# A change to a kernel

A Trainium2 kernel in Tile for eight cores. Each change is traced through the code before it is run; then its result is given, and at the end why.

## The inputs

From the reference program:

~~~python
D_MODEL = 1024
BATCH = 1
SEQ = 1024
DEPTH = 1
N_META = 16
GRID_W = 64
HEAD_DIM = 128
N_Q_HEADS = 8
N_KV_HEADS = 2
Q_GROUP = N_Q_HEADS // N_KV_HEADS
Q_WIDTH = N_Q_HEADS * HEAD_DIM
KV_WIDTH = N_KV_HEADS * HEAD_DIM
RNN_WIDTH = D_MODEL
RNN_BLOCKS = 8
RNN_BLOCK = RNN_WIDTH // RNN_BLOCKS
CONV_W = 4
CONV_PAD_L = CONV_W // 2
CONV_PAD_R = CONV_W - 1 - CONV_PAD_L
RG_C = 8.0
ROPE_THETA = 10000.0
ROPE_AXIS_DIM = HEAD_DIM // 2
ROPE_PAIRS = ROPE_AXIS_DIM // 2
Q_BLOCK = 128
D_FF = ((8 * D_MODEL + 3 * 256 - 1) // (3 * 256)) * 256
IN_WIDTH = Q_WIDTH + 2 * KV_WIDTH + 2 * RNN_WIDTH + 2 * D_MODEL
EPS = 1e-6
kernel_name = 'hybrid_rglru_axial_gqa_encoder_block'
_drawn_inputs = setup_float32
def setup_float32(seed: int = 0) -> dict:
    key = jax.random.key(0)
    ks = jax.random.split(key, 20)
    f32 = jnp.float32
    def nrm(k, shape, fan_in):
        return jax.random.normal(k, shape, f32) * (fan_in ** -0.5)
    x = jax.random.normal(ks[0], (BATCH, SEQ, D_MODEL), f32)
    meta_tokens = jax.random.normal(ks[1], (N_META, D_MODEL), f32)
    norm1_g = 1.0 + 0.05 * jax.random.normal(ks[2], (DEPTH, D_MODEL), f32)
    w_in = nrm(ks[3], (DEPTH, D_MODEL, IN_WIDTH), D_MODEL)
    conv_w = nrm(ks[4], (DEPTH, CONV_W, RNN_WIDTH), CONV_W)
    conv_b = 0.02 * jax.random.normal(ks[5], (DEPTH, RNN_WIDTH), f32)
    rg_wa = nrm(ks[6], (DEPTH, 2, RNN_BLOCKS, RNN_BLOCK, RNN_BLOCK), RNN_BLOCK)
    rg_ba = 0.02 * jax.random.normal(ks[7], (DEPTH, 2, RNN_WIDTH), f32)
    rg_wx = nrm(ks[8], (DEPTH, 2, RNN_BLOCKS, RNN_BLOCK, RNN_BLOCK), RNN_BLOCK)
    rg_bx = 0.02 * jax.random.normal(ks[9], (DEPTH, 2, RNN_WIDTH), f32)
    a_c = jax.random.uniform(ks[10], (DEPTH, 2, RNN_WIDTH), f32, 0.9, 0.999)
    s = a_c ** (1.0 / RG_C)
    rg_lambda = jnp.log(s) - jnp.log1p(-s)
    q_norm_g = 1.0 + 0.05 * jax.random.normal(ks[11], (DEPTH, HEAD_DIM), f32)
    k_norm_g = 1.0 + 0.05 * jax.random.normal(ks[12], (DEPTH, HEAD_DIM), f32)
    w_out = nrm(ks[13], (DEPTH, D_MODEL, D_MODEL), D_MODEL)
    norm2_g = 1.0 + 0.05 * jax.random.normal(ks[14], (DEPTH, D_MODEL), f32)
    w_ffn_in = nrm(ks[15], (DEPTH, D_MODEL, 2 * D_FF), D_MODEL)
    w_ffn_out = nrm(ks[16], (DEPTH, D_FF, D_MODEL), D_FF)
    return {'x': x, 'meta_tokens': meta_tokens, 'norm1_g': norm1_g, 'w_in': w_in,
            'conv_w': conv_w, 'conv_b': conv_b, 'rg_wa': rg_wa, 'rg_ba': rg_ba,
            'rg_wx': rg_wx, 'rg_bx': rg_bx, 'rg_lambda': rg_lambda,
            'q_norm_g': q_norm_g, 'k_norm_g': k_norm_g, 'w_out': w_out,
            'norm2_g': norm2_g, 'w_ffn_in': w_ffn_in, 'w_ffn_out': w_ffn_out}
def setup_float32(seed=0):
    import zlib
    import numpy as np
    out = dict(_drawn_inputs(seed))
    spreads = {}
    factors = {'meta_tokens': 2.69, 'rg_ba': 41.979, 'rg_bx': 27.751, 'q_norm_g': 8.0, 'k_norm_g': 8.0}
    for name, (base, spread) in spreads.items():
        noise = np.random.default_rng([zlib.crc32(name.encode()), seed]).standard_normal(out[name].shape)
        drawn = base * np.exp(spread * noise) if base else spread * noise
        out[name] = __import__('jax').numpy.asarray(drawn.astype(out[name].dtype))
    for name, factor in factors.items():
        out[name] = (out[name] * factor).astype(out[name].dtype)
    return out
def setup_inputs():
    return {k: jnp.asarray(v).astype(jnp.bfloat16) for k, v in setup_float32(0).items()}
~~~

## The kernel

This version passes the check below. Parts that the changes do not touch are left out, as marked.

~~~python
# ... lines 1 to 3 stand in the diff
from concourse import mybir
F32 = mybir.dt.float32
BF = mybir.dt.bfloat16
AF = mybir.ActivationFunctionType
ALU = mybir.AluOpType
AX = mybir.AxisListType
EIGHT = ("core_a", "core_b", "hbm")
# ... lines 11 to 16 stand in the diff
        "x": (None, EIGHT, None),
        "conv_w": (None, None, EIGHT),
        "conv_b": (None, EIGHT),
        "rg_wa": (None, None, EIGHT, None, None),
# ... lines 21 to 25 left out
def _rope_tables():
# ... lines 27 to 32 left out
    rows = np.zeros((128, 2, 8, 32), f)
# ... lines 34 to 40 left out
    q = np.concatenate([rows.reshape(128, -1), cols.reshape(128, -1)], 1)
    return np.ascontiguousarray(own.transpose(1, 0, 2, 3, 4)), np.ascontiguousarray(q.astype(f))
def kernel(tc, ins, outs):
    nc = tc.nc
    V, A, G, PE, SP = nc.vector, nc.scalar, nc.gpsimd, nc.tensor, nc.sync
    out = outs[0]
    x = ins["x"][0]
    w_in = ins["w_in"][0]
# ... lines 49 to 55 stand in the diff
        d = SP.dma_start(out=dst, in_=src)
        if len(chain) >= 2:
            tc.add_manual_dep(d.ins, chain[-2].ins.name, SYNC, reason="weight stream depth")
        if after is not None:
            tc.add_manual_dep(d.ins, after.ins.name, SYNC, reason="behind the exchange")
        chain.append(d)
        return d
# ... lines 63 to 67 left out
    ):
        wfc = [wp.tile([128, 8, 2, 512 if c < 5 else 256], BF, name=f"wffi{c}") for c in range(6)]
        wout = wp.tile([128, 8, 1024], BF, name="wout")
        g2b = lp.tile([128, 1024], BF, name="g2b")
        xb = lp.tile([128, 1024], BF, name="xb")
        ident = lp.tile([128, 128], BF, name="ident")
        eps = lp.tile([128, 2], F32, name="eps")
        mixr = lp.tile([128, 8, 128], BF, name="mixr")
        st = lp.tile([128, 96], F32, name="st")
        def psS(name):
            return ps.tile([128, 1024], F32, name=name, tag="S", bufs=2)
        def psP(name):
            return ps.tile([128, 512], F32, name=name, tag="P", bufs=2)
        def psPT(name):
            return ps.tile([128, 1024], BF, name=name, tag="PT")
        def psO(name):
            return ps.tile([128, 512], F32, name=name, tag="O")
        with tc.sbuf_pool(name="ph1", bufs=1) as p1:
            xnT = p1.tile([128, 2, 8, 8, 64], BF, name="xnT")
# ... lines 87 to 94 stand in the diff
            diag = p1.tile([128, 4, 128], BF, name="diag")
            QT = p1.tile([128, 8, 128], BF, name="QT")
            qsc = p1.tile([128, 2, 8], F32, name="qsc")
            cv = p1.tile([128, 16], F32, name="cv")
            hb = p1.tile([128, 4], F32, name="hb")
            lt = p1.tile([128, 16], F32, name="lt")
            cc4 = p1.tile([128, 4], F32, name="cc4")
# ... lines 102 to 113 stand in the diff
            ropek = pA.tile([128, 1, 2, 2, 32], F32, name="ropek")
            ropeq = pA.tile([128, 576], F32, name="ropeq")
# ... lines 116 to 132 stand in the diff
            V.memset(xr[:, 0:2], 0.0)
            V.memset(xr[:, 1042:1044], 0.0)
# ... lines 135 to 142 stand in the diff
            G.dma_start(out=vec[7:9, :], in_=ins["rg_bx"][0])
            G.dma_start(out=vec[9:11, :], in_=ins["rg_lambda"][0])
            SPL = 576
            V.scalar_tensor_tensor(sqj[:, SPL:1024], xb[:, SPL:1024], 1.0 / 1024, xb[:, SPL:1024],
                                   ALU.mult, ALU.mult, accum_out=st[:, 1:2])
            V.tensor_scalar_add(st[:, 2:3], st[:, 1:2], EPS)
# ... lines 149 to 155 stand in the diff
            for h in range(2):
                V.scalar_tensor_tensor(xn[:, 512 * h:512 * h + 512], xb[:, 512 * h:512 * h + 512], st[:, 4:5],
# ... lines 158 to 163 stand in the diff
            for h in range(2):
                cc.remote_dma_broadcast_einops(xnT[:, h], xown[:, :, h], remote_sem=cc.sems[h],
# ... lines 166 to 177 stand in the diff
                PE.matmul(kvp[:], lhsT=xown[:, k].rearrange("p h t -> p (h t)"), rhs=wkv[:, k, :], start=(k == 0), stop=(k == 7))
            xmT = pA.tile([128, 8, 16], BF, name="xmT")
            mo = psO("pTm")
            tpm = mo[:, 0:64].bitcast(BF)
            for k in range(8):
                PE.transpose(tpm[:, 16 * k:16 * k + 16], xnm[:, 128 * k:128 * k + 128], ident[0:16, 0:16])
            tv = mo[:, 64:72].bitcast(BF)
            PE.transpose(tv[:, 0:11], vec[0:11, :], ident[0:11, 0:11])
# ... lines 186 to 194 left out
            kvm = psP("kvm")
# ... lines 196 to 200 left out
            for h in range(2):
                A.activation(sqj[:, 128 * h:128 * h + 128], kvp[:, 128 * h:128 * h + 128], AF.Square,
                             accum_out=st[:, 8 + h:9 + h])
# ... lines 204 to 222 left out
            for h in range(2):
                PE.transpose(tk[:, 128 * h:128 * h + 128], kn[:, h, :], ident[:])
            for h in range(2):
                V.tensor_copy(kvs[:, 4 * h:4 * h + 4, 0, :],
                              tk[:, 128 * h:128 * h + 128].unsqueeze(1).to_broadcast([128, 4, 128]))
            cc.remote_dma_broadcast_einops(kvg[:], kvs[:], remote_sem=cc.sems[2], rearrange="R p S j t -> S p R j t")
            cc.wait_inc(cc.sems[2], 16, acquire=[kvg[:]])
            kv_trig = cc.last_trigger
            w3src = w_in[:, 2560:5632].rearrange("(k p) (b c) -> p k b c", p=128, c=1024)
# ... lines 232 to 249 stand in the diff
            lam = cv[:, 9:11]
            V.scalar_tensor_tensor(lt[:, 0:2], lam, -1.0, lam, ALU.mult, ALU.min)
            A.activation(lt[:, 2:4], lt[:, 0:2], AF.Exp)
            V.tensor_scalar_add(lt[:, 4:6], lt[:, 2:4], 1.0)
            A.activation(lt[:, 6:8], lt[:, 4:6], AF.Ln)
            V.scalar_tensor_tensor(lt[:, 8:10], lt[:, 4:6], -1.0, lt[:, 2:4], ALU.add, ALU.subtract)
            V.reciprocal(lt[:, 10:12], lt[:, 4:6])
            V.tensor_tensor(lt[:, 8:10], lt[:, 8:10], lt[:, 10:12], ALU.mult)
# ... lines 258 to 265 left out
            ccol = pA.tile([128, 2, 32], F32, name="ccol")
            scol = pA.tile([128, 2, 32], F32, name="scol")
            def bt(ap):
                return ap.unsqueeze(1).to_broadcast([128, 8, 32])
            for h in range(2):
                V.tensor_tensor(crow[:, :, h, :], rq[:, 0], bt(gq[:, 0, h, :]), ALU.mult)
                V.tensor_tensor(ccol[:, h, :], cq[:, 0], gq[:, 1, h, :], ALU.mult)
            V.scalar_tensor_tensor(srow[:, :, 0, :], rq[:, 1], -1.0, bt(gq[:, 0, 1, :]), ALU.mult, ALU.mult)
# ... lines 274 to 285 stand in the diff
                    PE.matmul(pp.rearrange("p (r t) -> p r t", r=8), lhsT=w[:, k, :], rhs=xnT[:, h, k, :, :],
                              start=(k == 0), stop=(k == 7))
            def qrope(h):
                t0 = 4 * h
                A.activation(qs[:], qp[:, t0:t0 + 4, :], AF.Square)
                q4 = qp[:, t0:t0 + 4, :].rearrange("p t (a h i) -> p t a h i", a=2, h=2)
                o1 = q1[:].rearrange("p t (a h i) -> p t a h i", a=2, h=2)
                o2 = q2[:].rearrange("p t (a h i) -> p t a h i", a=2, h=2)
                V.tensor_tensor(o1[:, :, 0], q4[:, :, 0], crow[:, t0:t0 + 4], ALU.mult)
                V.tensor_tensor(o2[:, :, 0], q4[:, :, 0, ::-1, :], srow[:, t0:t0 + 4], ALU.mult)
                V.tensor_tensor(o1[:, :, 1], q4[:, :, 1], ccol[:].unsqueeze(1).to_broadcast([128, 4, 2, 32]), ALU.mult)
                V.tensor_tensor(o2[:, :, 1], q4[:, :, 1, ::-1, :],
                                scol[:].unsqueeze(1).to_broadcast([128, 4, 2, 32]), ALU.mult)
                V.tensor_tensor(qn[:, t0:t0 + 4, :], q1[:], q2[:], ALU.add)
                V.tensor_reduce(st[:, 24 + t0:28 + t0], qs[:], AX.X, ALU.add)
                A.activation(st[:, 32 + t0:36 + t0], st[:, 24 + t0:28 + t0], AF.Ln, bias=eps[:, 1:2])
                A.activation(qsc[:, 0, t0:t0 + 4], st[:, 32 + t0:36 + t0], AF.Exp, scale=-0.5)
                V.tensor_scalar_mul(qsc[:, 1, t0:t0 + 4], qsc[:, 0, t0:t0 + 4], -1.0)
            def qtr(h):
                tq = psPT("pTq")
                for t in range(4):
                    PE.transpose(tq[:, 128 * t:128 * t + 128], qn[:, 4 * h + t, :], ident[:])
# ... lines 308 to 332 stand in the diff
                          ins["w_out"][0][512 * h + 256 * q:512 * h + 256 * q + 256, :].rearrange("(k p) c -> p k c", p=128))
            wffi_d = ins["w_ffn_in"][0]
            def load_ffi(c, after=None):
                w = 512 if c < 5 else 256
                for gu in range(2):
                    o = gu * 2816 + c * 512
                    src = wffi_d[:, o:o + w].rearrange("(k p) c -> p k c", p=128)
# ... lines 340 to 379 stand in the diff
                                 accum_out=nb[:, t, 3:4])
                def scale(t):
                    V.tensor_scalar(nb[:, t, 4:5], nb[:, t, 2:3], nb[:, t, 3:4], 2.0, ALU.add, ALU.mult)
                    V.reciprocal(nb[:, t, 5:6], nb[:, t, 4:5])
                    V.tensor_scalar(Pt[t][:], Pt[t][:], nb[:, t, 5:6], None, ALU.mult)
                def ptr(t):
                    if t % 2 == 0:
                        Ox[t // 2] = psO("O")
                    O = Ox[t // 2]
                    PTst[t] = psPT("PT")
                    for r in range(8):
                        PE.transpose(PTst[t][:, 128 * r:128 * r + 128], Pt[t][:, 128 * r:128 * r + 128], ident[:])
                    c0 = 256 + 64 * (t % 2)
                    PE.transpose(O[0:16, c0:c0 + 64].bitcast(BF), Pt[t][:, 1024:1040], ident[:])
                def evac(t):
                    O = Ox[t // 2]
# ... lines 396 to 402 stand in the diff
                    O = Ox[t // 2]
                    o = 128 * (t % 2)
# ... lines 405 to 411 stand in the diff
                    o = 128 * (t0 % 2)
                    V.scalar_tensor_tensor(att[:, 128 * t0:128 * (t0 + n)], tga[:, 128 * t0:128 * (t0 + n)], 1.0,
                                           O[:, o:o + 128 * n], ALU.add, ALU.mult)
                def mixadd(t0, n):
                    h, j = t0 // 4, t0 % 4
                    V.tensor_tensor(mix[:, 2 * j:2 * (j + n), 64 * h:64 * h + 64],
# ... lines 418 to 433 stand in the diff
                    return pp
                def th_act(d):
                    A.activation(th[:, d], tr[:, d], AF.Tanh, bias=cc4[:, 2 + d:3 + d], scale=cc4[:, 2 + d:3 + d])
                def a_act(d):
                    A.activation(tr[:, d], tr[:, d], AF.Exp, bias=cc4[:, d:d + 1], scale=cc4[:, d:d + 1])
# ... lines 439 to 444 stand in the diff
                    V.tensor_tensor(u2[:, d], u1[:, d], u2[:, d], ALU.mult)
                def scan(d):
                    if d == 0:
                        V.tensor_tensor_scan(hs[:, 0, :], tr[:, 0, :], u2[:, 0, :], 0.0, ALU.mult, ALU.add)
                    else:
                        V.tensor_tensor_scan(hs[:, 1, ::-1], tr[:, 1, ::-1], u2[:, 1, ::-1], 0.0, ALU.mult, ALU.add)
                def rnn_add():
                    hv = hs[:, :, 16:1040].rearrange("p d (r h t) -> p d h r t", r=8, h=2)
# ... lines 453 to 554 stand in the diff
                mixadd(6, 2)
                cc.remote_dma_broadcast_einops(mixr[:], mix[:], remote_sem=cc.sems[3], rearrange="R p S t -> S p R t")
                cc.wait_inc(cc.sems[3], 16, acquire=[mixr[:]])
# ... lines 558 to 599 stand in the diff
                    A.activation(hT[:, 0:4, :].rearrange("p k t -> p (k t)"), tp[:, 0:512], AF.Copy)
                else:
                    V.tensor_copy(hT[:, 4:8, :].rearrange("p k t -> p (k t)"), tp[:, 512:1024])
            actT = p2.tile([128, NFF, 128], BF, name="actT")
            for f0 in range(0, NFF, 4):
                n = min(4, NFF - f0)
                gp = psS("gp")
                up = psP("up")
                for gu, pp in ((0, gp), (1, up)):
                    for i in range(n):
                        f = f0 + i
                        for k in range(8):
                            PE.matmul(pp[:, 128 * i:128 * i + 128],
                                      lhsT=wfc[f // 4][:, k, gu, 128 * (f % 4):128 * (f % 4) + 128], rhs=hT[:, k, :],
                                      start=(k == 0), stop=(k == 7))
                sg = p2.tile([128, 512], BF, name="sg", tag="sg", bufs=2)
# ... lines 616 to 629 stand in the diff
                                                   repeat="R p c -> S p R c")
                    c2.wait_inc(c2.sems[ci], 16, acquire=[og[ci][:]])
                    SP.dma_start(out=out[0, :, o:o + w].rearrange("(r p) c -> p r c", p=128), in_=og[ci][:])
~~~

## The check

Each version is built for the chip and then run in the instruction-level simulator with its race detector on. The run must end, and the outputs must be finite and agree with the reference within bounds. A version can fail by a data race, a semaphore race, a deadlock, NaN or inf, wrong values, a read of memory that it has not written, or a refusal by the build. The simulator fills memory that was never written with NaN and refuses most reads of bytes that still belong to an earlier tile. Tile gives a tile its slot at its first write; tiles of one tag take their slots in the order in which the code first writes them, while other ready work may be reordered; a deadlock over slots is found when the kernel is built.

## Change 1, to the kernel above

~~~diff
--- before.py
+++ after.py
@@ -1,3 +1,4 @@
+import ml_dtypes
 import numpy as np
 import concourse.bass as bass
 import concourse.tile as tile
@@ -11,6 +12,7 @@
 GROUPS = [list(range(8))]
 EPS = 1e-6
 NFF = 22
+NPRE = 3
 SYNC = mybir.DependencyInfo(mybir.DependencyClass.Sync, mybir.DependencyReason.DATA)
 def input_shard_spec():
     return {
@@ -49,7 +51,11 @@
     own_np, q_np = _rope_tables()
     ropek_d = nc.inline_tensor(own_np, name="rope_own")
     ropeq_d = nc.inline_tensor(q_np, name="rope_q")
-    ident_d = nc.inline_tensor(np.eye(128, dtype=np.float32), name="ident_f32")
+    ident_d = nc.inline_tensor(np.eye(128).astype(ml_dtypes.bfloat16), name="ident_bf")
+    sel_np = np.zeros((128, 8, 2), np.float32)
+    sel_np[:, 0:4, 0] = 1.0
+    sel_np[:, 4:8, 1] = 1.0
+    sel_d = nc.inline_tensor(sel_np, name="head_sel")
     pid = SP.partition_id()
     chain = []
     def wload(dst, src, after=None):
@@ -87,8 +93,9 @@
             w5 = p1.tile([128, 2, 8, 128], BF, name="w5")
             w3 = p1.tile([128, 8, 3, 128], BF, name="w3")
             kvg = p1.tile([128, 8, 2, 128], BF, name="kvg")
-            kmT = p1.tile([128, 1, 16], BF, name="kmT")
-            vm = p1.tile([16, 1, 128], BF, name="vm")
+            kmT = p1.tile([128, 16], BF, name="kmT")
+            vm = p1.tile([16, 128], BF, name="vm")
+            sel = p1.tile([128, 1, 2], F32, name="sel")
             wa = p1.tile([128, 4, 128], BF, name="wa")
             xr = p1.tile([128, 1044], BF, name="xr")
             xc = p1.tile([128, 1040], BF, name="xc")
@@ -102,12 +109,13 @@
             sm = p1.tile([128, 8, 16], F32, name="sm")
             mxm = p1.tile([128, 8], F32, name="mxm")
             nb = p1.tile([128, 8, 8], F32, name="nb")
+            qn = p1.tile([128, 8, 128], BF, name="qn")
             mix = p1.tile([128, 8, 128], BF, name="mix")
             pA_cm = tc.sbuf_pool(name="front", bufs=1)
             pA = pA_cm.__enter__()
-            identf = pA.tile([128, 128], F32, name="identf")
             wkv = pA.tile([128, 8, 512], BF, name="wkv")
-            g1b = pA.tile([128, 1024], BF, name="g1b")
+            rows = pA.tile([1, 2304], BF, name="rows")
+            ones = pA.tile([1, 128], BF, name="ones")
             gqk = pA.tile([128, 2, 128], BF, name="gqk")
             vec = pA.tile([16, 128], BF, name="vec")
             xm = pA.tile([16, 1024], BF, name="xm")
@@ -116,17 +124,18 @@
             xown = pA.tile([128, 8, 2, 64], BF, name="xown")
             sqj = pA.tile([128, 1024], BF, name="sqj")
             SP.dma_start(out=xb[:], in_=x[:, :])
-            A.dma_start(out=g1b[:], in_=ins["norm1_g"][0:1, :].to_broadcast([128, 1024]))
-            A.dma_start(out=identf[:], in_=ident_d[:, :])
+            A.dma_start(out=rows[:, 0:1024], in_=ins["norm1_g"][0:1, :])
+            A.dma_start(out=ident[:], in_=ident_d[:, :])
             A.preload_act_table_set("natural_log_exp_and_others")
             for h in range(2):
                 SP.dma_start(out=wkv[:, 4 * h:4 * h + 4, :],
                              in_=w_in[512 * h:512 * h + 512, 1024:1536].rearrange("(k p) c -> p k c", p=128))
             SP.dma_start(out=ropek[:], in_=ropek_d[:, bass.ds(pid, 1), :, :, :])
+            SP.dma_start(out=sel[:], in_=sel_d[:, bass.ds(pid, 1), :])
             for j, base in ((1, 1536), (0, 0)):
                 SP.dma_start(out=w5[:, j, :, :],
                              in_=w_in[:, bass.ds(pid * 128 + base, 128)].rearrange("(k p) c -> p k c", p=128))
-            SP.dma_start(out=ropeq[:], in_=ropeq_d[:, :])
+            V.memset(ones[:], 1.0)
             V.memset(eps[:, 0:1], EPS)
             V.memset(eps[:, 1:2], 128 * EPS)
             V.memset(st[:], 0.0)
@@ -135,8 +144,9 @@
             col_cm = tc.collective(replica_groups=GROUPS, shared_outs=[xnT[:], kvg[:], mixr[:]], sems=4)
             cc = col_cm.__enter__()
             G.dma_start(out=xm[:], in_=ins["meta_tokens"][:, :])
-            G.dma_start(out=gqk[:, 1, :], in_=ins["k_norm_g"][0:1, :].to_broadcast([128, 128]))
-            G.dma_start(out=gqk[:, 0, :], in_=ins["q_norm_g"][0:1, :].to_broadcast([128, 128]))
+            G.dma_start(out=rows[:, 2176:2304], in_=ins["k_norm_g"][0:1, :])
+            G.dma_start(out=rows[:, 2048:2176], in_=ins["q_norm_g"][0:1, :])
+            G.dma_start(out=rows[:, 1024:2048], in_=ins["norm2_g"][0:1, :])
             G.dma_start(out=vec[0:4, :], in_=ins["conv_w"][0])
             G.dma_start(out=vec[4:5, :], in_=ins["conv_b"][0:1, :])
             G.dma_start(out=vec[5:7, :], in_=ins["rg_ba"][0])
@@ -149,7 +159,12 @@
             A.activation(sqj[:, 0:SPL], xb[:, 0:SPL], AF.Square, accum_out=st[:, 0:1])
             A.activation(st[:, 3:4], st[:, 0:1], AF.Ln, bias=st[:, 2:3], scale=1.0 / 1024)
             A.activation(st[:, 4:5], st[:, 3:4], AF.Exp, scale=-0.5)
-            V.tensor_copy(ident[:], identf[:])
+            g1b = psS("g1b")
+            gp2 = psS("g2p")
+            gqp = psP("gqp")
+            for b in range(2):
+                PE.matmul(g1b[:, 512 * b:512 * b + 512], lhsT=ones[:], rhs=rows[:, 512 * b:512 * b + 512],
+                          start=True, stop=True)
             xn = pA.tile([128, 1024], BF, name="xn")
             xnm = pA.tile([16, 1024], BF, name="xnm")
             tp = psPT("pTx")
@@ -158,6 +173,10 @@
                                        g1b[:, 512 * h:512 * h + 512], ALU.mult, ALU.mult)
                 for k in range(4 * h, 4 * h + 4):
                     PE.transpose(tp[:, 128 * k:128 * k + 128], xn[:, 128 * k:128 * k + 128], ident[:])
+            PE.matmul(gqp[:, 0:256], lhsT=ones[:], rhs=rows[:, 2048:2304], start=True, stop=True)
+            for b in range(2):
+                PE.matmul(gp2[:, 512 * b:512 * b + 512], lhsT=ones[:], rhs=rows[:, 1024 + 512 * b:1536 + 512 * b],
+                          start=True, stop=True)
             tpv = tp[:].rearrange("p (k h t) -> p h k t", k=8, h=2)
             V.tensor_copy(xown[:, :, 0], tpv[:, 0])
             A.activation(xown[:, :, 1], tpv[:, 1], AF.Copy)
@@ -166,12 +185,14 @@
                                                repeat="R p k t -> S p k R t")
                 cc.wait_inc(cc.sems[h], 16, acquire=[xnT[:, h]])
             ag_trig = cc.last_trigger
-            wad = wload(wa[:, 0:2, :], ins["rg_wa"][0, :, 0].rearrange("d p c -> p d c"), after=ag_trig)
+            d = SP.dma_start(out=ropeq[:], in_=ropeq_d[:, :])
+            tc.add_manual_dep(d.ins, ag_trig.ins.name, SYNC, reason="behind the exchange")
+            wload(wa[:, 0:2, :], ins["rg_wa"][0, :, 0].rearrange("d p c -> p d c"), after=ag_trig)
             wload(wa[:, 2:4, :], ins["rg_wx"][0, :, 0].rearrange("d p c -> p d c"))
-            V.scalar_tensor_tensor(sqj[0:16, 0:1024], xm[:], 1.0 / 1024, xm[:], ALU.mult, ALU.mult,
-                                   accum_out=st[0:16, 5:6])
-            A.activation(st[0:16, 6:7], st[0:16, 5:6], AF.Ln, bias=eps[0:16, 0:1])
+            A.activation(sqj[0:16, 0:1024], xm[:], AF.Square, accum_out=st[0:16, 5:6])
+            A.activation(st[0:16, 6:7], st[0:16, 5:6], AF.Ln, bias=eps[0:16, 0:1], scale=1.0 / 1024)
             A.activation(st[0:16, 7:8], st[0:16, 6:7], AF.Exp, scale=-0.5)
+            A.activation(gqk[:].rearrange("p g d -> p (g d)"), gqp[:, 0:256], AF.Copy)
             V.scalar_tensor_tensor(xnm[:], xm[:], st[0:16, 7:8], g1b[0:16, :], ALU.mult, ALU.mult)
             kvp = psP("kvp")
             for k in range(8):
@@ -232,18 +253,17 @@
             for b in range(3):
                 wload(w3[:, :, b, :], w3src[:, :, b, bass.ds(pid * 128, 128)], after=kv_trig if b == 0 else None)
             A.activation(xr[:, 2:18], pxm[:, 0:16], AF.Copy)
-            for h in range(2):
-                A.activation(sqj[0:16, 256 + 128 * h:384 + 128 * h], kvm[0:16, 128 * h:128 * h + 128], AF.Square,
-                             accum_out=st[0:16, 10 + h:11 + h])
-            A.activation(st[0:16, 14:16], st[0:16, 10:12], AF.Ln, bias=eps[0:16, 0:1], scale=1.0 / 128)
-            A.activation(st[0:16, 18:20], st[0:16, 14:16], AF.Exp, scale=-0.5)
-            knm = pA.tile([16, 2, 128], BF, name="knm")
-            for h in range(2):
-                V.scalar_tensor_tensor(knm[:, h, :], kvm[0:16, 128 * h:128 * h + 128], st[0:16, 18 + h:19 + h],
-                                       gqk[0:16, 1, :], ALU.mult, ALU.mult)
-            kmT2 = pA.tile([128, 2, 16], BF, name="kmT2")
-            vm2 = pA.tile([16, 2, 128], BF, name="vm2")
-            A.activation(vm2[:], kvm[0:16, 256:512].rearrange("p (h d) -> p h d", h=2), AF.Copy)
+            kvo = pA.tile([16, 2, 128], F32, name="kvo")
+            kv5 = kvm[0:16, :].rearrange("p (j h d) -> p j h d", j=2, h=2)
+            V.tensor_scalar(kvo[:], kv5[:, :, 0, :], sel[0:16, 0, 0:1], None, ALU.mult)
+            V.scalar_tensor_tensor(kvo[:], kv5[:, :, 1, :], sel[0:16, 0, 1:2], kvo[:], ALU.mult, ALU.add)
+            A.activation(sqj[0:16, 256:384], kvo[:, 0, :], AF.Square, accum_out=st[0:16, 10:11])
+            A.activation(st[0:16, 14:15], st[0:16, 10:11], AF.Ln, bias=eps[0:16, 0:1], scale=1.0 / 128)
+            A.activation(st[0:16, 18:19], st[0:16, 14:15], AF.Exp, scale=-0.5)
+            knm = pA.tile([16, 128], BF, name="knm")
+            V.scalar_tensor_tensor(knm[:], kvo[:, 0, :], st[0:16, 18:19], gqk[0:16, 1, :], ALU.mult, ALU.mult)
+            A.activation(vm[:], kvo[:, 1, :], AF.Copy)
+            A.activation(g2b[:], gp2[:], AF.Copy)
             V.tensor_scalar_mul(hb[:], cv[:, 5:9], 0.5)
             for j in range(4):
                 V.tensor_scalar(diag[:, j, :], ident[:], cv[:, j:j + 1], None, ALU.mult)
@@ -274,12 +294,10 @@
             V.tensor_tensor(srow[:, :, 1, :], rq[:, 1], bt(gq[:, 0, 0, :]), ALU.mult)
             V.scalar_tensor_tensor(scol[:, 0, :], cq[:, 1], -1.0, gq[:, 1, 1, :], ALU.mult, ALU.mult)
             V.tensor_tensor(scol[:, 1, :], cq[:, 1], gq[:, 1, 0, :], ALU.mult)
-            pxr = psS("pxr")
             qp = psS("qp").rearrange("p (t d) -> p t d", t=8)
             q1 = pA.tile([128, 4, 128], F32, name="q1")
             q2 = pA.tile([128, 4, 128], F32, name="q2")
             qs = pA.tile([128, 4, 128], BF, name="qs")
-            qn = pA.tile([128, 8, 128], BF, name="qn")
             xrv = xr[:, 18:1042].rearrange("p (r h t) -> p h r t", r=8, h=2)
             def proj(pp, w, h):
                 for k in range(8):
@@ -308,25 +326,26 @@
                 V.tensor_copy(QT[:, 4 * h:4 * h + 4, :].rearrange("p t d -> p (t d)"), tq[:, 0:512])
                 smp = psP("smp")
                 for t in range(4):
-                    PE.matmul(smp[:, 16 * t:16 * t + 16], lhsT=QT[:, 4 * h + t, :], rhs=kmT[:, 0, :], start=True, stop=True)
+                    PE.matmul(smp[:, 16 * t:16 * t + 16], lhsT=QT[:, 4 * h + t, :], rhs=kmT[:], start=True, stop=True)
                 V.tensor_copy(sm[:, 4 * h:4 * h + 4, :].rearrange("p t c -> p (t c)"), smp[:, 0:64])
                 V.tensor_reduce(mxm[:, 4 * h:4 * h + 4], sm[:, 4 * h:4 * h + 4, :], AX.X, ALU.max)
-            tkm = psO("pTkm")[:, 0:16].bitcast(BF)
-            for h in range(2):
-                PE.transpose(tkm[:, 16 * h:16 * h + 16], knm[:, h, :], ident[0:16, 0:16])
-            V.tensor_copy(kmT2[:].rearrange("p h t -> p (h t)"), tkm)
-            hsel = pid // 4
-            SP.dma_start(out=kmT[:], in_=kmT2[:, bass.ds(hsel, 1), :])
-            SP.dma_start(out=vm[:], in_=vm2[:, bass.ds(hsel, 1), :])
-            for h in range(2):
-                proj(pxr[:, 512 * h:512 * h + 512], w5[:, 1], h)
-                A.activation(xrv[:, h], pxr[:, 512 * h:512 * h + 512].rearrange("p (r t) -> p r t", r=8), AF.Copy)
+            def xr_half(h):
+                pxr = psP("pxr")
+                proj(pxr[:], w5[:, 1], h)
+                A.activation(xrv[:, h], pxr[:].rearrange("p (r t) -> p r t", r=8), AF.Copy)
+            def q_half(h):
                 for j in range(4):
                     for k in range(8):
-                        PE.matmul(qp[:, 4 * h + j, :], lhsT=xnT[:, h, k, 2 * j:2 * j + 2, :].rearrange("p r t -> p (r t)"), rhs=w5[:, 0, k, :],
-                                  start=(k == 0), stop=(k == 7))
-                qrope(h)
-            wload(g2b[:], ins["norm2_g"][0:1, :].to_broadcast([128, 1024]))
+                        PE.matmul(qp[:, 4 * h + j, :], lhsT=xnT[:, h, k, 2 * j:2 * j + 2, :].rearrange("p r t -> p (r t)"),
+                                  rhs=w5[:, 0, k, :], start=(k == 0), stop=(k == 7))
+            xr_half(0)
+            tkm = psO("pTkm")[:, 0:8].bitcast(BF)
+            PE.transpose(tkm, knm[:], ident[0:16, 0:16])
+            V.tensor_copy(kmT[:], tkm)
+            q_half(0)
+            qrope(0)
+            q_half(1)
+            qrope(1)
             for h in range(2):
                 for q in range(2):
                     wload(wout[:, 4 * h + 2 * q:4 * h + 2 * q + 2, :],
@@ -340,40 +359,39 @@
                     for kh in range(2):
                         wload(wfc[c][:, 4 * kh:4 * kh + 4, gu, 0:w], src[:, 4 * kh:4 * kh + 4, :],
                               after=after if kh == 0 and gu == 0 else None)
-            for c in range(4):
+            for c in range(NPRE):
                 load_ffi(c)
+            Sx = {}
+            def s_mm(t):
+                Sx[t] = S = psS("S")
+                for b in range(2):
+                    PE.matmul(S[:, 512 * b:512 * b + 512].rearrange("p (r t) -> p r t", r=4), lhsT=QT[:, t, :],
+                              rhs=kvg[:, 4 * b:4 * b + 4, 0, :], start=True, stop=True)
             qtr(0)
-            for (o, n) in ((0, 512), (512, 512), (1024, 16)):
-                pc = psP("pc")
-                for j in range(4):
-                    PE.matmul(pc[:, 0:n], lhsT=diag[:, j, :], rhs=xr[:, o + j:o + j + n], start=(j == 0), stop=(j == 3))
-                A.activation(xc[:, o:o + n], pc[:, 0:n], AF.Identity, bias=cv[:, 4:5])
-            qtr(1)
+            s_mm(0)
+            xr_half(1)
             pA_cm.__exit__(None, None, None)
             with tc.sbuf_pool(name="mid", bufs=1, reuse_waits="tile") as pB:
+                Pb = [pB.tile([128, 1040], BF, name=f"P{i}") for i in range(2)]
                 tr = pB.tile([128, 2, 1040], F32, name="tr")
+                ti = pB.tile([128, 2, 1040], BF, name="ti")
                 th = pB.tile([128, 2, 1040], F32, name="th")
-                ti = pB.tile([128, 2, 1040], BF, name="ti")
+                gel = pB.tile([128, 1024], BF, name="gel")
+                tga = pB.tile([128, 1024], BF, name="tga")
+                tgr = pB.tile([128, 1024], BF, name="tgr")
                 u1 = pB.tile([128, 2, 1040], BF, name="u1")
                 u2 = pB.tile([128, 2, 1040], BF, name="u2")
                 hs = pB.tile([128, 2, 1040], BF, name="hs")
-                gel = pB.tile([128, 1024], BF, name="gel")
-                tga = pB.tile([128, 1024], BF, name="tga")
-                tgr = pB.tile([128, 1024], BF, name="tgr")
                 rnn = pB.tile([128, 1024], BF, name="rnn")
+                gg = pB.tile([128, 1024], BF, name="gg")
                 Pt, PTst, PTmst = {}, {}, {}
-                Sx, Ox = {}, {}
-                def s_mm(t):
-                    Sx[t] = S = psS("S")
-                    for b in range(2):
-                        PE.matmul(S[:, 512 * b:512 * b + 512].rearrange("p (r t) -> p r t", r=4), lhsT=QT[:, t, :],
-                                  rhs=kvg[:, 4 * b:4 * b + 4, 0, :], start=True, stop=True)
+                Ox = {}
                 def smax(t):
                     V.tensor_reduce(nb[:, t, 0:1], Sx[t][:], AX.X, ALU.max)
                     V.scalar_tensor_tensor(nb[:, t, 1:2], nb[:, t, 0:1], mxm[:, t:t + 1], qsc[:, 1, t:t + 1],
                                            ALU.max, ALU.mult)
                 def exps(t):
-                    Pt[t] = P = pB.tile([128, 1040], BF, name="P", tag="P", bufs=2)
+                    Pt[t] = P = Pb[t % 2]
                     A.activation(P[:, 0:1024], Sx[t][:], AF.Exp, bias=nb[:, t, 1:2], scale=qsc[:, 0, t:t + 1],
                                  accum_out=nb[:, t, 2:3])
                     A.activation(P[:, 1024:1040], sm[:, t, :], AF.Exp, bias=nb[:, t, 1:2], scale=qsc[:, 0, t:t + 1],
@@ -396,7 +414,11 @@
                     c0 = 256 + 64 * (t % 2)
                     pts = pB.tile([128, 1024], BF, name="PTs", tag="PTs", bufs=2)
                     ptm = pB.tile([16, 128], BF, name="PTms", tag="PTms", bufs=2)
-                    V.tensor_copy(pts[:], PTst[t][:])
+                    if t < 7:
+                        V.tensor_copy(pts[:], PTst[t][:])
+                    else:
+                        A.activation(pts[:, 0:384], PTst[t][:, 0:384], AF.Copy)
+                        V.tensor_copy(pts[:, 384:1024], PTst[t][:, 384:1024])
                     V.tensor_copy(ptm[:], O[0:16, c0:c0 + 64].bitcast(BF))
                     PTst[t], PTmst[t] = pts, ptm
                 def pv(t):
@@ -405,7 +427,7 @@
                     for r in range(8):
                         PE.matmul(O[:, o:o + 128], lhsT=kvg[:, r, 1, :], rhs=PTst[t][:, 128 * r:128 * r + 128],
                                   start=(r == 0), stop=False)
-                    PE.matmul(O[:, o:o + 128], lhsT=vm[:, 0, :], rhs=PTmst[t][:], start=False, stop=True)
+                    PE.matmul(O[:, o:o + 128], lhsT=vm[:], rhs=PTmst[t][:], start=False, stop=True)
                 att = pB.tile([128, 1024], BF, name="att")
                 def gate_o(t0, n):
                     O = Ox[t0 // 2]
@@ -418,16 +440,30 @@
                                     att[:, 128 * t0:128 * (t0 + n)].rearrange("p (r t) -> p r t", t=64),
                                     rnn[:, 128 * t0:128 * (t0 + n)].rearrange("p (r t) -> p r t", t=64), ALU.add)
                 def gate_mm(d, s):
-                    pp = psS("pg")
-                    ex = psP("pgx")
-                    for b in range(2):
-                        PE.matmul(pp[:, 512 * b:512 * b + 512], lhsT=wa[:, 2 * s + d, :], rhs=xc[:, 512 * b:512 * b + 512],
-                                  start=True, stop=True)
-                    PE.matmul(ex[:, 0:16], lhsT=wa[:, 2 * s + d, :], rhs=xc[:, 1024:1040], start=True, stop=True)
                     dst = tr if s == 0 else ti
                     bias = hb[:, 2 * s + d:2 * s + d + 1]
-                    A.activation(dst[:, d, 0:1024], pp[:], AF.Tanh, bias=bias, scale=0.5)
-                    A.activation(dst[:, d, 1024:1040], ex[:, 0:16], AF.Tanh, bias=bias, scale=0.5)
+                    for b in range(2):
+                        pp = psP("pg")
+                        PE.matmul(pp[:], lhsT=wa[:, 2 * s + d, :], rhs=xc[:, 512 * b:512 * b + 512], start=True, stop=True)
+                        A.activation(dst[:, d, 512 * b:512 * b + 512], pp[:], AF.Tanh, bias=bias, scale=0.5)
+                def gate_ends():
+                    pp = psP("pge")
+                    for s in range(2):
+                        for d in range(2):
+                            PE.matmul(pp[:, 32 * s + 16 * d:32 * s + 16 * d + 16], lhsT=wa[:, 2 * s + d, :],
+                                      rhs=xc[:, 1024:1040], start=True, stop=True)
+                    for s in range(2):
+                        for d in range(2):
+                            dst = tr if s == 0 else ti
+                            A.activation(dst[:, d, 1024:1040], pp[:, 32 * s + 16 * d:32 * s + 16 * d + 16], AF.Tanh,
+                                         bias=hb[:, 2 * s + d:2 * s + d + 1], scale=0.5)
+                def conv():
+                    for (o, n) in ((0, 512), (512, 512), (1024, 16)):
+                        pc = psP("pc")
+                        for j in range(4):
+                            PE.matmul(pc[:, 0:n], lhsT=diag[:, j, :], rhs=xr[:, o + j:o + j + n],
+                                      start=(j == 0), stop=(j == 3))
+                        A.activation(xc[:, o:o + n], pc[:, 0:n], AF.Identity, bias=cv[:, 4:5])
                 def fill(j, h):
                     pp = psP("pf")
                     proj(pp[:], w3[:, :, j, :], h)
@@ -439,6 +475,9 @@
                 def u1_pool(d):
                     G.tensor_tensor(u1[:, d], ti[:, d], xc[:], ALU.mult)
                     G.tensor_tensor(u1[:, d], u1[:, d], xc[:], ALU.add)
+                def gg_pool():
+                    G.tensor_tensor(gg[:], tgr[:], gel[:], ALU.mult)
+                    G.tensor_tensor(gg[:], gg[:], gel[:], ALU.add)
                 def u2_dve(d):
                     V.scalar_tensor_tensor(u2[:, d], tr[:, d], 1.0, th[:, d], ALU.add, ALU.mult)
                 def mul_dve(d):
@@ -453,102 +492,103 @@
                     rv = rnn[:].rearrange("p (h r t) -> p h r t", h=2, r=8)
                     for h in range(2):
                         V.tensor_tensor(rv[:, h], hv[:, 0, h], hv[:, 1, h], ALU.add)
-                s_mm(0)
                 smax(0)
+                exps(0)
+                conv()
+                qtr(1)
+                s_mm(1)
                 A.preload_act_table_set("exp_and_others")
-                exps(0)
-                f = fill(1, 0)
-                A.activation(tga[:, 0:512], f[:], AF.Tanh, scale=0.5)
+                gate_ends()
                 gate_mm(0, 0)
-                s_mm(1)
-                scale(0)
+                gate_mm(1, 0)
                 smax(1)
                 exps(1)
+                scale(0)
                 ptr(0)
+                s_mm(2)
+                th_act(0)
+                th_act(1)
+                gate_mm(0, 1)
+                fa0 = fill(1, 0)
                 evac(0)
-                gate_mm(1, 0)
-                th_act(0)
-                fg0 = fill(0, 0)
                 pv(0)
-                s_mm(2)
-                scale(1)
+                u1_pool(0)
                 smax(2)
                 exps(2)
+                A.activation(tga[:, 0:512], fa0[:], AF.Tanh, scale=0.5)
+                scale(1)
                 ptr(1)
+                s_mm(3)
+                gate_mm(1, 1)
+                fg0 = fill(0, 0)
                 evac(1)
+                pv(1)
+                u1_pool(1)
+                smax(3)
+                scale(2)
+                ptr(2)
+                gate_o(0, 2)
+                evac(2)
                 fg1 = fill(0, 1)
-                pv(1)
-                th_act(1)
+                pv(2)
                 A.activation(gel[:, 0:512], fg0[:], AF.Gelu_apprx_tanh)
                 A.activation(gel[:, 512:1024], fg1[:], AF.Gelu_apprx_tanh)
-                gate_mm(0, 1)
                 for d in range(2):
                     A.activation(th[:, d], th[:, d], AF.Sqrt, scale=-1.0 / 16)
                 A.preload_act_table_set("exp_and_others")
-                u1_pool(0)
-                s_mm(3)
-                scale(2)
-                smax(3)
                 exps(3)
+                s_mm(4)
                 a_act(0)
-                ptr(2)
-                gate_o(0, 2)
-                evac(2)
-                f = fill(2, 0)
-                A.activation(tgr[:, 0:512], f[:], AF.Tanh, scale=0.5)
-                pv(2)
-                gate_mm(1, 1)
-                a_act(1)
-                u1_pool(1)
-                s_mm(4)
+                smax(4)
                 scale(3)
-                smax(4)
-                exps(4)
                 ptr(3)
                 u2_dve(0)
                 evac(3)
-                f = fill(2, 1)
-                A.activation(tgr[:, 512:1024], f[:], AF.Tanh, scale=0.5)
+                fr0 = fill(2, 0)
                 pv(3)
+                exps(4)
+                s_mm(5)
+                a_act(1)
+                A.activation(tgr[:, 0:512], fr0[:], AF.Tanh, scale=0.5)
                 mul_dve(0)
-                s_mm(5)
+                smax(5)
                 scale(4)
-                smax(5)
-                exps(5)
-                ptr_ = None
                 gate_o(2, 2)
                 ptr(4)
+                evac(4)
+                exps(5)
+                s_mm(6)
+                fr1 = fill(2, 1)
+                pv(4)
+                A.activation(tgr[:, 512:1024], fr1[:], AF.Tanh, scale=0.5)
+                gg_pool()
                 scan(0)
-                evac(4)
-                f = fill(1, 1)
-                A.activation(tga[:, 512:1024], f[:], AF.Tanh, scale=0.5)
-                pv(4)
+                smax(6)
+                scale(5)
+                ptr(5)
                 u2_dve(1)
-                s_mm(6)
-                scale(5)
-                smax(6)
+                evac(5)
                 exps(6)
-                ptr(5)
-                V.scalar_tensor_tensor(gel[:], tgr[:], 1.0, gel[:], ALU.add, ALU.mult)
-                evac(5)
+                s_mm(7)
+                fa1 = fill(1, 1)
                 pv(5)
+                A.activation(tga[:, 512:1024], fa1[:], AF.Tanh, scale=0.5)
                 mul_dve(1)
-                s_mm(7)
-                scale(6)
                 smax(7)
                 exps(7)
+                scale(6)
+                ptr(6)
                 gate_o(4, 2)
-                ptr(6)
-                scan(1)
                 evac(6)
                 pv(6)
+                scan(1)
                 scale(7)
                 ptr(7)
                 rnn_add()
                 evac(7)
                 pv(7)
                 A.preload_act_table_set("natural_log_exp_and_others")
-                V.tensor_tensor(rnn[:], rnn[:], gel[:], ALU.mult)
+                V.tensor_tensor(rnn[:], rnn[:], gg[:], ALU.mult)
                 mixadd(0, 4)
                 mixadd(4, 2)
                 gate_o(6, 2)
@@ -558,42 +598,41 @@
                 mix_trig = cc.last_trigger
             col_cm.__exit__(None, None, None)
         with tc.sbuf_pool(name="ph2", bufs=1, reuse_waits="tile") as p2:
-            wffo_t = []
             wfo_d = ins["w_ffn_out"][0].rearrange("(k p) c -> p k c", p=128)
-            FC = [(0, 4), (4, 8), (8, 12), (12, 16), (16, 19), (19, 22)]
-            for (a, b) in FC:
-                wffo_t.append(p2.tile([128, b - a, 1024], BF, name=f"wffo{a}"))
-            load_ffi(4, after=mix_trig)
-            load_ffi(5)
-            for (a, b), t_ in zip(FC, wffo_t):
-                for m in range(a, b, 2):
-                    e = min(b, m + 2)
-                    wload(t_[:, m - a:e - a, :], wfo_d[:, m:e, :])
-            ffo = {}
-            for (a, b), t_ in zip(FC, wffo_t):
-                for f in range(a, b):
-                    ffo[f] = t_[:, f - a, :]
+            wffo = [p2.tile([128, NFF, 512], BF, name=f"wffo{h}") for h in range(2)]
+            for c in range(NPRE, 6):
+                load_ffi(c, after=mix_trig if c == NPRE else None)
+            for h in range(2):
+                for m in range(0, NFF, 4):
+                    e = min(NFF, m + 4)
+                    wload(wffo[h][:, m:e, :], wfo_d[:, m:e, 512 * h:512 * h + 512])
             h2 = p2.tile([128, 1024], F32, name="h2")
+            hg = p2.tile([128, 1024], F32, name="hg")
             sq2 = p2.tile([128, 1024], BF, name="sq2")
             hn = p2.tile([128, 1024], BF, name="hn")
             hT = p2.tile([128, 8, 128], BF, name="hT")
+            pieces = [(0, 512), (512, 256), (768, 256)]
+            pps = []
             for b in range(2):
                 pp = psP("po")
                 for k in range(8):
                     PE.matmul(pp[:], lhsT=mixr[:, k, :], rhs=wout[:, k, 512 * b:512 * b + 512],
                               start=(k == 0), stop=(k == 7))
-                V.tensor_tensor(h2[:, 512 * b:512 * b + 512], pp[:], xb[:, 512 * b:512 * b + 512], ALU.add)
-                A.activation(sq2[:, 512 * b:512 * b + 512], h2[:, 512 * b:512 * b + 512], AF.Square,
-                             accum_out=st[:, 64 + b:65 + b])
-                if b == 0:
-                    V.tensor_scalar(st[:, 66:67], st[:, 64:65], 1.0 / 1024, EPS, ALU.mult, ALU.add)
-            A.activation(st[:, 67:68], st[:, 65:66], AF.Ln, bias=st[:, 66:67], scale=1.0 / 1024)
+                pps.append(pp)
+            for i, (o, w) in enumerate(pieces):
+                sl = slice(o, o + w)
+                V.tensor_tensor(h2[:, sl], pps[o // 512][:, o % 512:o % 512 + w], xb[:, sl], ALU.add)
+                A.activation(sq2[:, sl], h2[:, sl], AF.Square, accum_out=st[:, 64 + i:65 + i])
+            V.tensor_scalar(st[:, 70:71], st[:, 64:65], 1.0 / 1024, EPS, ALU.mult, ALU.add)
+            V.tensor_tensor(hg[:, 0:512], h2[:, 0:512], g2b[:, 0:512], ALU.mult)
+            V.scalar_tensor_tensor(st[:, 71:72], st[:, 65:66], 1.0 / 1024, st[:, 70:71], ALU.mult, ALU.add)
+            A.activation(st[:, 67:68], st[:, 66:67], AF.Ln, bias=st[:, 71:72], scale=1.0 / 1024)
             A.activation(st[:, 68:69], st[:, 67:68], AF.Exp, scale=-0.5)
             A.preload_act_table_set("silu_and_others")
+            V.tensor_tensor(hg[:, 512:1024], h2[:, 512:1024], g2b[:, 512:1024], ALU.mult)
             tp = psPT("pT2")
             for b in range(2):
-                V.scalar_tensor_tensor(hn[:, 512 * b:512 * b + 512], h2[:, 512 * b:512 * b + 512], st[:, 68:69],
-                                       g2b[:, 512 * b:512 * b + 512], ALU.mult, ALU.mult)
+                V.tensor_scalar(hn[:, 512 * b:512 * b + 512], hg[:, 512 * b:512 * b + 512], st[:, 68:69], None, ALU.mult)
                 for k in range(4 * b, 4 * b + 4):
                     PE.transpose(tp[:, 128 * k:128 * k + 128], hn[:, 128 * k:128 * k + 128], ident[:])
                 if b == 0:
@@ -616,14 +655,14 @@
                 A.activation(sg[:, 0:128 * n], gp[:, 0:128 * n], AF.Silu)
                 V.tensor_tensor(actT[:, f0:f0 + n, :].rearrange("p f t -> p (f t)"), up[:, 0:128 * n], sg[:, 0:128 * n],
                                 ALU.mult)
-            CH = [(0, 512), (512, 256), (768, 256)]
+            CH = [(0, 256), (256, 256), (512, 256), (768, 256)]
             og = [p2.tile([128, 8, w], BF, name=f"og{o}") for (o, w) in CH]
             ot = [p2.tile([128, w], BF, name=f"ot{o}") for (o, w) in CH]
             with tc.collective(replica_groups=GROUPS, shared_outs=[t_[:] for t_ in og], sems=len(CH)) as c2:
                 for ci, (o, w) in enumerate(CH):
                     pp = psP("pfo")
                     for f in range(NFF):
-                        PE.matmul(pp[:, 0:w], lhsT=actT[:, f, :], rhs=ffo[f][:, o:o + w],
+                        PE.matmul(pp[:, 0:w], lhsT=actT[:, f, :], rhs=wffo[o // 512][:, f, o % 512:o % 512 + w],
                                   start=(f == 0), stop=(f == NFF - 1))
                     V.tensor_tensor(ot[ci][:], pp[:, 0:w], h2[:, o:o + w], ALU.add)
                     c2.remote_dma_broadcast_einops(og[ci][:], ot[ci][:], remote_sem=c2.sems[ci],
~~~

### Trace

1. The diff in order.
- Imports, `NPRE = 3`, bf16 identity `ident_d`, and new `sel_d` [128,8,2].
- p1: `kmT`, `vm` lose a dimension; `sel` is new; `qn` moves in from `pA`.
- `pA`: `identf`, `g1b` go; `rows` [1,2304] and `ones` [1,128] arrive.
- Loads: `norm1_g`, `norm2_g`, q and k gains go to `rows`; `ident` is loaded directly; `ropeq` moves behind the exchange.
- PSUM: `g1b`, `gp2` (tag S) and `gqp` (tag P) hold broadcasts made by K=1 matmuls.
- The meta keys and values are selected through `sel` into `kvo`; two DMAs go.
- `pxr` becomes two P tiles; q, conv and gates are reordered; `Pb` is two fixed tiles; `gg` is new.
- Phase 2: `wffo` is split by column half, `hg` is new, the norm has three pieces, the output four chunks and four semaphores.

2. `rows` layout. norm1 fills 0:1024, norm2 1024:2048, q 2048:2176, k 2176:2304. `gqp[:, 0:256]` takes 2048:2304, so `gqk[:, 0]` is q and `gqk[:, 1]` is k. `gp2` at b=1 takes 1536:2048. Each matmul has K=1 and at most 512 fp32 columns, one bank. Every byte is written before its read.

3. Operands. `xn` and `xnm` read `xb` or `xm` from SBUF and `g1b` from PSUM. The second `kvo` instruction reads `kv5` from PSUM and `kvo` from SBUF. The Trainium skill's PSUM page allows one PSUM tensor input for VectorE, and that is kept. The new Pool instructions in `gg_pool` read only `tgr`, `gel` and `gg`, all SBUF.

4. Does `sel` choose the same head as `hsel = pid // 4`? Cores 0..3 get (1,0) and cores 4..7 (0,1). `kv5` splits 512 as j,h,d; `kvo[:, 0]` is the key and `kvo[:, 1]` the value. Yes. `knm` transposes into `psO("pTkm")[:, 0:8].bitcast(BF)`, 16 even-count bf16 columns. `V.tensor_copy(kmT[:], tkm)` stands before `qtr(0)`, and `vm` before `pv(0)`.

5. Meta norm: the sum of squares is now unscaled, and `scale=1.0 / 1024` moved to the Ln. Equal value. `wad` is no longer bound; no printed line reads it.

6. Tag S, two slots of two banks. The order is `g1b`, `gp2`, perhaps `pxm` (its allocation is left out), `qp`, S0, S1 and so on. `g1b` ends at `xnm` and `gp2` at the `g2b` copy, both needing only earlier work. Without `pxm` there, `qp` follows `g1b`, S0 follows `gp2`, and S1 follows `qp`, whose last readers are in `qrope(1)`. Then S(t+1) needs `exps(t-1)`: `s_mm(2)` stands after `exps(1)`, `s_mm(4)` after `exps(3)`, `s_mm(7)` after `exps(6)`. No wait reaches forward.

7. Tag P, two slots. `gqp` is freed by the `gqk` copy, so `kvm` can follow `kvp`. `fa0` lives from `fill(1, 0)` to its Tanh with no P tile written between. `fg0` and `fg1` hold both slots until the Gelus; between them stand `ptr(2)` and `pv(2)`, which take PT and O only. `po` twice holds both slots until the h2 adds; `up` follows. No cycle.

8. Tag O: `ptr(2)` takes O1 before the line `gate_o(0, 2)`, whose read frees O0. Can the queues lock? PE reaches O1's transpose and waits for `gate_o`. That needs `pv(1)`, earlier on PE, and `tga[:, 0:512]`, made on ACT from `fa0` after `exps(2)`; `s_mm(2)` and `fa0` are earlier on PE. DVE can run `gate_o` before `evac(2)`. At t=4 and t=6 `gate_o` precedes `ptr`. Closed.

9. `Pb[t % 2]`: `exps(2)` rewrites `Pb[0]` after `ptr(0)`; `exps(4)` after `ptr(2)`; `exps(7)` after `ptr(5)`. Every rewrite follows the earlier readers in the code, so Tile orders it.

10. Tiles used after `pA` exits: `qtr(1)` reads `qn`, now in p1; `conv` reads `diag`, `xr`, `cv`, all p1; `exps` reads `sm`, `nb`, `qsc`. Both `qrope` calls and `xr_half(1)` precede the exit. Nothing stale is read.

11. Gates. `gate_ends` makes four closed single-matmul groups at columns 0:64 of one bank. `tr` is complete before `th_act`; `ti[:, d]` before `u1_pool(d)`; `a_act(d)` follows Sqrt and precedes `u2_dve(d)`. `mul_dve`, `scan`, `rnn_add` come in order. Both `tgr` halves precede `gg_pool`; `gg = (tgr+1)·gel` multiplies `rnn` once. `tga[:, 512:1024]` precedes `gate_o(4, 2)`. `conv` reads at most `xr[1043]` of 1044 columns, after both halves are written.

12. `evac(7)`: ACT and DVE read one PT bank in disjoint columns. The skill's PSUM page makes even two reads a collision if simultaneous. Both reads are of one tile, and Tile serializes a same-bank pair within a tensor. Closed.

13. Space while mid is open, bytes per partition rounded to 32.
- Persistent: wfc 90112, wout 16384, g2b 2048, xb 2048, ident 256, eps 32, mixr 2048, st 384: 113312.
- p1: 16384+4096+6144+4096+32+256+32+1024+2112+2080+1024+2048+64+64+32+64+32+512+32+256+2048+2048 = 44480.
- mid: P 4160, tr 8320, ti 4160, th 8320, gel/tga/tgr 6144, u1/u2/hs 12480, rnn and gg 4096, PTs 4096, PTms 512, att 2048: 54336.
- Sum 212128, against about 208 KiB, about 212,800 bytes. It fits by about 700 bytes; the skill's SBUF page gives 208 KiB as approximate, so this is a thin margin.
- Phase 2: 113312 + wffo 45056, h2 and hg 8192, sq2/hn/hT 6144, actT 5632, sg 2048, og 16384, ot 2048 = 198816. It fits.

14. Phase 2 values. Pieces are 512, 256, 256; `pps[1]` gives 0:256 and 256:512. `st[70]` is s0/1024+EPS, `st[71]` adds s1/1024, and Ln adds s2/1024: the full mean. `hg·rstd` equals the old product. Chunk 3, o=768, reads `wffo[1][:, f, 256:512]`. The loads cover m=0,4,..,20 with the last to 22. `load_ffi` covers 0..2 then 3..5. There are four chunks and four semaphores, one each.

15. `ropeq` and SP: its manual edge points to `ag_trig`, earlier work that needs no `ropeq`. `crow` and `ccol` read it later as a tracked tile. The `gel` Gelus and Sqrt precede the `exp_and_others` preload, and `exps(0)` runs with a set that holds exp.

16. Every followed suspicion closed. The riskiest new access is the two-engine read in `evac(7)`, closed by bank tracking within the tile; the thinnest margin is the about 700 bytes of step 13. The forecast is a pass, with the space refusal as the leading alternative.

Verdict before the run: it passes the check (chance of passing: 80 in 100).

### Result

The version passed the check.

## Why change 1 passed

A near version deadlocked:

~~~text
concourse.bass_interp.DeadlockException: Deadlock detected!
Tile pc_513 (needed by I-514, InstMatmult from kernel.py::465) is waiting for a slot of tag 'P' of pool 'ps' (bufs=2); all of that tag's slots are held by pc_501, pc_507.
If the tiles on a line above must be live at the same time, raise bufs= for their tag or give some of them another tag.
Core 0, ins I-479, BassTilePoolBoundary (release boundary of pool front) from kernel.py::374 deadlocked waiting for instruction I-520, InstMatmult from kernel.py::325 to complete in instruction I-479
[cut]
~~~

From that version to this one:

~~~diff
--- before.py
+++ after.py
@@ -110,4 +110,5 @@
             mxm = p1.tile([128, 8], F32, name="mxm")
             nb = p1.tile([128, 8, 8], F32, name="nb")
+            qn = p1.tile([128, 8, 128], BF, name="qn")
             mix = p1.tile([128, 8, 128], BF, name="mix")
             pA_cm = tc.sbuf_pool(name="front", bufs=1)
@@ -298,5 +299,4 @@
             q2 = pA.tile([128, 4, 128], F32, name="q2")
             qs = pA.tile([128, 4, 128], BF, name="qs")
-            qn = pA.tile([128, 8, 128], BF, name="qn")
             xrv = xr[:, 18:1042].rearrange("p (r h t) -> p h r t", r=8, h=2)
             def proj(pp, w, h):
@@ -362,5 +362,4 @@
             for c in range(NPRE):
                 load_ffi(c)
-            nbt = {}
             Sx = {}
             def s_mm(t):
~~~

The place that could most easily have broken is the call `qtr(1)`, which this change moves behind `pA_cm.__exit__`. It transposes `qn`, and `qn = p1.tile([128, 8, 128], BF, name="qn")` keeps that tile out of pool `front`, so leaving `front` does not depend on it.

In the near version `qn` was a `pA` tile. The message says that the release boundary of pool front (I-479) waits for the matmul I-520. Counted from the hunk headers, line 325 is the `PE.transpose` in `qtr`, and I-520 comes after a matmul of `conv()`, so it is a `qtr(1)` transpose reading `qn`. I-514, the first matmul into the third `pc` tile of `conv()`, waits for a P slot held by pc_501 and pc_507. Those slots are freed by `A.activation(xc[:, o:o + n], ...)`. The message does not print the remaining link. Likely it is `exps(0)`, written before `conv()`: it fills `Pb[0]`, whose bytes in `mid` may be reused only after `front` is released, so ACT stops there ahead of the evacuations. PE then never gets past I-514 to I-520.

The deciding rule comes from the message: a pool's release waits for every access to its tiles, including one written after the exit. In the kernel before the change `qtr(1)` stood before the exit, so `qn` in `pA` was safe. Dropping `nbt = {}` is inert.

On a chip. No chip run of this version is shown, and a pass in the simulator leaves that open.

The trace in hindsight. The decisive step is 10, "`qtr(1)` reads `qn`, now in p1". It names the right line, but closes only on "Nothing stale is read"; the danger of a cycle through the release of `front` is never stated.

Step 11 is false in "conv reads at most `xr[1043]`": with `o=1024`, `n=16`, `j=3` the slice is 1027:1043, so the last column read is 1042.

Step 8 is false in "At t=4 and t=6 `gate_o` precedes `ptr`": at t=6 the code writes `ptr(6)` before `gate_o(4, 2)`. That wait closes as the one at t=2 does, since `gate_o(4, 2)` needs only `pv(5)` and the Tanh of `fa1`, both written before `ptr(6)`.

Step 7 skips the three `pc` tiles, the ones that blocked in the near version. Step 16 picks `evac(7)` as riskiest, while the near version's run shows that the lifetime of `qn` was.

Step 6 is conditional on the left-out allocation of `pxm`. The totals of step 13, recounted as 212128 and about 700 free, hold for the printed tiles, and the pass settles that the space suffices.

To carry over. When a change moves a call past the exit of a pool, list every tile the call reads and see which pool holds it: a tile of the closed pool makes its release wait for that call, which can itself sit behind work that needs the released space.
